# A change to a kernel

A Trainium2 kernel in raw Bass. Each change is traced through the code before it is run; then its result is given, and at the end why.

## The inputs

From the reference program:

~~~python
D_MODEL = 1024
BATCH = 1
SEQ = 512
DEPTH = 2
CHUNK = 64
ROPE_THETA = 10000.0
EPS = 1e-6
NEG = -1e30
N_BRANCH = 3
A_HEADS = 8
A_KV_HEADS = 2
A_HEAD_DIM = 64
A_WINDOW = 128
A_WIN_CHUNKS = A_WINDOW // CHUNK
A_WIDTH = A_HEADS * A_HEAD_DIM
A_KV_WIDTH = A_KV_HEADS * A_HEAD_DIM
B_HEADS = 4
B_KEY_DIM = 64
B_VAL_DIM = 128
B_GATE_RANK = 16
B_GATE_TAU = 16.0
B_KW = B_HEADS * B_KEY_DIM
B_WIDTH = B_HEADS * B_VAL_DIM
C_HEADS = 8
C_Q_RANK = 256
C_KV_RANK = 128
C_NOPE = 64
C_ROPE = 32
C_V = 64
C_WIDTH = C_HEADS * C_V
Q_BLOCK = 128
IN_SIZES = (
    A_WIDTH, A_KV_WIDTH, A_KV_WIDTH, A_WIDTH,
    B_KW, B_KW, B_WIDTH, B_GATE_RANK, B_WIDTH,
    C_Q_RANK, C_KV_RANK, C_ROPE, C_WIDTH,
    N_BRANCH * D_MODEL,
)
IN_WIDTH = sum(IN_SIZES)
kernel_name = "hybrid_swa_gla_mla_gated_merge"
_drawn_inputs = setup_inputs
def setup_inputs(seed: int = 0) -> dict:
    key = jax.random.key(seed)
    ks = jax.random.split(key, 18)
    f32 = jnp.float32
    def nrm(k, shape, scale):
        return jax.random.normal(k, shape, f32) * scale
    return {
        "x": nrm(ks[0], (BATCH, SEQ, D_MODEL), 1.0),
        "norm_g": 1.0 + nrm(ks[1], (DEPTH, D_MODEL), 0.02),
        "w_in": nrm(ks[2], (DEPTH, D_MODEL, IN_WIDTH), D_MODEL ** -0.5),
        "a_sinks": nrm(ks[3], (DEPTH, A_HEADS), 0.5),
        "w_oa": nrm(ks[4], (DEPTH, A_WIDTH, D_MODEL), A_WIDTH ** -0.5),
        "w_alpha": nrm(ks[5], (DEPTH, B_GATE_RANK, B_KW), B_GATE_RANK ** -0.5),
        "b_alpha": nrm(ks[6], (DEPTH, B_KW), 0.1),
        "b_head_g": 1.0 + nrm(ks[7], (DEPTH, B_VAL_DIM), 0.02),
        "w_ob": nrm(ks[8], (DEPTH, B_WIDTH, D_MODEL), B_WIDTH ** -0.5),
        "cq_g": 1.0 + nrm(ks[9], (DEPTH, C_Q_RANK), 0.02),
        "w_uq": nrm(ks[10], (DEPTH, C_Q_RANK, C_HEADS * (C_NOPE + C_ROPE)), C_Q_RANK ** -0.5),
        "ckv_g": 1.0 + nrm(ks[11], (DEPTH, C_KV_RANK), 0.02),
        "w_ukv": nrm(ks[12], (DEPTH, C_KV_RANK, C_HEADS * (C_NOPE + C_V)), C_KV_RANK ** -0.5),
        "w_oc": nrm(ks[13], (DEPTH, C_WIDTH, D_MODEL), C_WIDTH ** -0.5),
        "w_out": nrm(ks[14], (DEPTH, D_MODEL, D_MODEL), D_MODEL ** -0.5),
        "final_g": 1.0 + nrm(ks[15], (D_MODEL,), 0.02),
    }
def setup_inputs(seed=0):
    import zlib
    import numpy as np
    out = dict(_drawn_inputs(seed))
    spreads = {}
    factors = {'norm_g': 2.807,
     'a_sinks': 64.0,
     'b_alpha': 2.679,
     'b_head_g': 6.168,
     'cq_g': 8.0,
     'ckv_g': 8.0,
     'final_g': 8.214}
    for name, (base, spread) in spreads.items():
        noise = np.random.default_rng([zlib.crc32(name.encode()), seed]).standard_normal(out[name].shape)
        drawn = base * np.exp(spread * noise) if base else spread * noise
        out[name] = __import__('jax').numpy.asarray(drawn.astype(out[name].dtype))
    for name, factor in factors.items():
        out[name] = (out[name] * factor).astype(out[name].dtype)
    return out
~~~

## The kernel

This version passes the check below. Parts that the changes do not touch are left out, as marked.

~~~python
from contextlib import ExitStack
import numpy as np
import concourse.bass as bass
from concourse import mybir
F32 = mybir.dt.float32
F32R = mybir.dt.float32r
ALU = mybir.AluOpType
ACT = mybir.ActivationFunctionType
AX_X = mybir.AxisListType.X
DEPTH, D, S, CHUNK, P = 2, 1024, 512, 64, 128
EPS, NEG = 1e-6, -1e30
KT = D // P
TT = S // P
NC = S // CHUNK
A_HEADS, A_KV, A_DH = 8, 2, 64
GROUP = A_HEADS // A_KV
B_HEADS, B_DK, B_DV, B_RANK, B_TAU = 4, 64, 128, 16, 16.0
C_HEADS, C_QR, C_KVR, C_NOPE, C_ROPE, C_V = 8, 256, 128, 64, 32, 64
C_DH = C_NOPE + C_ROPE
A_SCALE, C_SCALE = A_DH ** -0.5, C_DH ** -0.5
BR = 512 // P
PX = 0
PC = [1, 2, 7]
PN1 = [3, 4, 5, 6]
PQA = [8, 9, 13, 14]
PQB = [10, 17]
PN2 = [11, 12, 15, 16]
PG = [18, 34, 53]
PM = [22, 38, 57]
PO = [30, 49, 65]
PUKV, PUQ = 46, 47
PW = 69
PIECES = 77
RAW = HL = 3
LATE = 2
TURN_PARTS, SP_PARTS, ACT_PARTS = 16, 8, 12
WARM = 6
def outputs_of(p):
    if p in PN1 or p in PN2:
        return 0
    if any(o <= p < o + 4 for o in PO):
        return 2
    return {PUKV: 8, PUQ: 3, PUQ + 1: 3}.get(p, 1)
def first_output(p):
    return sum(outputs_of(q) for q in range(p))
def act_reads(p, o):
    return (p == PUKV and o % 2 == 0) or (p, o) == (PUQ, 2) or p == PUQ + 1
def by_act(r):
    return sum(first_output(p) + o < r for p in (PUKV, PUQ, PUQ + 1) for o in range(outputs_of(p)) if act_reads(p, o))
def by_dve(r):
    return r - by_act(r)
def emptied_by(r):
    by_scalar = by_act(r + 1) > by_act(r)
    return not by_scalar, by_scalar
def signals_before(p):
    return sum(max(outputs_of(q), 1) for q in range(p))
def gate_index(p):
    for b in range(3):
        if PG[b] <= p < PG[b] + 4:
            return b, p - PG[b]
        if PM[b] <= p < PM[b] + 8:
            return b, 4 + p - PM[b]
    return None
C_SETS = (((1, 0, 0), (1, 1, 256)), ((0, 0, 0), (2, 0, 128)), ((0, 1, 0), (2, 1, 128)), ((3, 0, 0),), ((3, 1, 0),))
MIXED = (1, 2)
def make_schedule():
    todo = [("begin", 0)]
    def piece(*ps):
        for p in ps:
            for q in range(4):
                todo.append(("quarter", 4 * p + q))
    def half(p, n):
        todo.extend(("quarter", 4 * p + 2 * n + q) for q in range(2))
    def step(*names):
        for name, i in names:
            todo.append((name, i))
# ... lines 77 to 133 left out
    def quarters(n):
        for _ in range(min(n, len(fill))):
            q = fill.pop(0)
            todo.append(("quarter", q))
            g = gate_index(q // 4)
            if q % 4 == 3 and g is not None:
                b, j = g
                todo.append(("tanh", 12 * b + j))
                if 1 <= j < BR:
                    todo.append(("silu", BR * b + j - 1))
                if j == BR - 1:
                    todo.append(("silu", BR * b + j))
    fill = [4 * p + q for p in [*range(PO[0], PO[0] + 4), *range(PG[1], PG[1] + 12)] for q in range(4)]
    def spread(events):
        done = 0
        for at, *steps in events:
            quarters(at - done)
            done = at
            todo.extend(steps)
        quarters(len(fill))
# ... lines 154 to 209 left out
SCHEDULE = make_schedule()
def make_sends():
    ready = [("turn_a", 1), ("turn_a", 3)] + [("turn_c", y) for y in range(len(C_SETS))]
    behind = [("turn_a", 1), ("turn_a", 3), ("turn_c", 0), ("values_a", 0)] + [("value_c", y) for y in range(len(C_SETS) - 2)]
    sends = {}
    for n in range(len(ready)):
        at = max(SCHEDULE.index(ready[n]), SCHEDULE.index(behind[n]))
        quarter = [i for name, i in SCHEDULE[:at] if name == "quarter"][-1] + 1
        sends.setdefault(quarter // 4 + (2 if quarter % 4 < 2 else 3), []).append(n)
    return sends
SENDS = make_sends()
AUX = [s for s in SCHEDULE if s[0] in ("rms", "rstd_nat", "gla_end", "latent", "turn_ab")]
HEAD_ORDER = (0, 2, 1, 3)
G_X, G_BH, G_CQ, G_CKV, SINKS = 0, 8, 9, 11, 12
PARAMS = 20
IDENT, MEMBER = 0, 128
K_TABLE = 130
LATER = 130 + 2 * TT * C_ROPE // 2
CONSTS = LATER + P
class Signal:
    def __init__(self, ctx, nc, name, per_layer, before=0):
        self.sem = ctx.enter_context(nc.semaphore(name))
        self.per_layer, self.before = per_layer, before
    def at(self, layer, n):
        assert n > 0 or self.before > 0, "a wait on a register's value needs it above zero"
        return layer * self.per_layer + (self.before + max(n, 1 - self.before))
def build_hybrid_trunk(nc, x_t, pieces, params, alpha, tables, consts, final_g, out, k_rope_dram):
    with ExitStack() as ctx:
        def sb(name, shape, dt=F32):
            return ctx.enter_context(nc.sbuf_tensor(name, shape, dt))
        def sig(name, per_layer, before=0):
            return Signal(ctx, nc, name, per_layer, before)
        xt = sb("xt", [P, KT, S])
# ... lines 243 to 252 left out
        bank_a = sb("bank_a", [P, 6144])
# ... lines 254 to 257 left out
        work = sb("work", [P, 7, S])
        y_pre = sb("y_pre", [P, S])
        con = sb("con", [P, LATER])
# ... lines 261 to 265 left out
        rstd_nat = sb("rstd_nat", [P, TT])
        decay = sb("decay", [P, 2 * NC])
        neg_sink = sb("neg_sink", [P, A_HEADS])
        top = sb("top", [P, 2, A_HEADS])
        neg_top = sb("neg_top", [P, 2, A_HEADS])
        sink_exp = sb("sink_exp", [P, TT, A_HEADS])
        sums = sb("sums", [P, TT, A_HEADS])
        recip = sb("recip", [P, A_HEADS])
        ones, ident = ones_r[:, :].bitcast(F32), con[:, IDENT:IDENT + P]
        later, member = bank_a[:, 2048:2048 + P], con[:, MEMBER:MEMBER + 32]
        prob = [*(work[:, i, :] for i in range(3)), bank_a[:, 3072:3584]]
        blocks = work[:, 3:7, :].rearrange("p j (k h r) -> p j k h r", k=4, h=GROUP)
        turned = [bank_g[:, 0:2048], bank_g[:, 2048:4096], lat[:, 0:2048].bitcast(F32)]
        turned_a = [t.rearrange("p (c i k a r n) -> p c i k a r n", c=2, i=2, k=4, a=2, r=2) for t in turned]
        turned_o = turned[0].rearrange("p (i a r b q n) -> p a b i r q n", i=4, a=2, r=2, b=2, q=2)
        turned_c = [t.rearrange("p (i k h n) -> p i k h n", i=4, k=4, h=TT) for t in turned]
# ... lines 282 to 293 left out
        sq = [merged[:, 0, :], merged[:, 1, :]]
        sq_sum, ln_ms, ab1, k_rot = merged[:, 2, :], merged[:, 3, :], merged[:, 4, :], merged[0:C_ROPE, 5, :]
        lat_rstd = merged[:, 6, :]
        state = merged[:, 0:4, :].rearrange("p a (c j v) -> p (a c) j v", c=2, j=2)
        o_sq = [merged[:, 4 + b, :] for b in range(4)]
        warm = merged[:, 7, :]
        totals = work[:, 6, 0:256]
        o_nat = prob
        o_pre = [bank_a[:, 2048:2560], bank_a[:, 2560:3072]]
        head_ss, head_ln = sums[:, 0:2, :].rearrange("p a b -> p (a b)"), sums[:, 2:4, :].rearrange("p a b -> p (a b)")
        head_rs, head_tmp = sink_exp[:, 0:2, :].rearrange("p a b -> p (a b)"), sink_exp[:, 2:4, :].rearrange("p a b -> p (a b)")
        cos_r, sin_r = gates[:, 0, :], gates[:, 1, :]
        latent = gates[:, 2:5, :]
        k_ab = gates[:, 5, 0:TT * 48].rearrange("p (t n) -> p t n", t=TT)
        k_prod = gates[:, 5, TT * 48:TT * 112].rearrange("p (i t n) -> p i t n", i=4, t=TT)
        k_cos, k_sin = [con[:, K_TABLE + 64 * i:K_TABLE + 64 * i + 64].rearrange("p (t n) -> p t n", t=TT) for i in range(2)]
        dec = gates[:, 6:8, :].rearrange("p a (t n) -> p (a t) n", t=2)
        soft = gates[:, 8:10, :].rearrange("p a (t n) -> p (a t) n", t=2)
        log_a = gates[:, 10:12, :].rearrange("p a (t n) -> p (a t) n", t=2)
        log_hi, log_lo = (y[:, 0:2, :].rearrange("p a (t n) -> p (a t) n", t=2) for y in (y_hi, y_lo))
        ring = [ctx.enter_context(nc.psum_tensor(f"ring{i}", [P, S], F32)) for i in range(3)]
        quad = ctx.enter_context(nc.psum_tensor("nat", [P, 4, S], F32))
        nat = [quad[:, i, :] for i in range(4)]
        aux = ctx.enter_context(nc.psum_tensor("aux", [P, S], F32))
        o_bank = aux
        nat_gate = quad[:, :, 256:512]
        o_t = o_bank[:, :].rearrange("p (f n) -> p f n", f=BR)
        o_a = [o_t, *(nat[i].rearrange("p (f n) -> p f n", f=BR) for i in range(3))]
        def tokens_of(i, tile):
            if i - TT in MIXED:
                g = i - TT - MIXED[0]
                return tile[:, 2 * g:2 * g + 2, :].rearrange("p f (s r n) -> p s f r n", s=2, r=2)[:, :, :, 0, :]
            t = i if i < TT else C_SETS[i - TT if i == TT else n_sets - 1][0][0]
            return tile[:, 0:BR, t * P:(t + 1) * P]
        def pre_of(i):
            return y_pre[:, :].rearrange("p (s f n) -> p s f n", s=2, f=2) if i - TT in MIXED else \
                y_pre[:, :].rearrange("p (f n) -> p f n", f=BR)
# ... lines 331 to 333 left out
        HEADS = ((0, slice(0, 256)), (1, slice(0, 256)), (0, slice(256, 512)), (1, slice(256, 512)))
# ... lines 335 to 345 left out
        ACT_TILES = KT - LATE
# ... lines 347 to 350 left out
        aux_ready, aux_free = sig("aux_ready", len(AUX)), sig("aux_free", len(AUX), 1)
# ... lines 352 to 356 left out
        rope_out = sig("rope_out", 10)
        k_rope_saved, k_rope_placed = sig("k_rope_saved", 16), sig("k_rope_placed", 64)
        q_rope_placed = sig("q_rope_placed", 256)
        gla_soft = sig("gla_soft", 3)
        later_set, log_hi_set, log_lo_set = sig("later_set", 0), sig("log_hi_set", 1), sig("log_lo_set", 1)
        gate_in, gate_log, decay_in, dec_set = sig("gate_in", 1), sig("gate_log", 1), sig("decay_in", 1), sig("dec_set", 1)
        k_dec_set, v_a_set, v_b_set = sig("k_dec_set", TT), sig("v_a_set", TT), sig("v_b_set", TT)
        v_cleared, v_shifted = sig("v_cleared", 1), sig("v_shifted", 32)
        lat_sq, lat_acc, lat_rs = sig("lat_sq", 3), sig("lat_acc", 1), sig("lat_rs", 2)
        lat_norm, lat_hi_set, lat_lo_set = sig("lat_norm", 3), sig("lat_hi_set", 3), sig("lat_lo_set", 3)
        state_in, state_set = sig("state_in", 4), sig("state_set", 2 * NC)
        read_done, read_sq, head_sum = sig("read_done", 4), sig("read_sq", 4), sig("head_sum", 4)
        head_std, head_nat, head_blocks = sig("head_std", 1), sig("head_nat", 4), sig("head_blocks", 4)
# ... lines 370 to 379 left out
        POOL_PARTS = TURN_PARTS - ACT_PARTS
# ... lines 381 to 392 left out
        HALF = D // 2
# ... lines 394 to 401 left out
        NA = TT * A_KV
        LN_EXP, SQRT = "natural_log_exp_and_others", "sqrt_and_others"
        SETUP = 16 * 4
        block = ctx.enter_context(nc.Block())
        def place_blocks(engine, group, part, placed):
            i, j = divmod(part, 4)
            dst = turned[group if group < 2 else 2 - group % 2]
            engine.dma_start(dst[32 * j:32 * j + 32, S * i:S * i + S],
                             work[32 * i:32 * i + 32, 3 + j, :]).then_inc(placed.sem, 16)
        @block.sync
        def _(sp):
            for j in range(KT):
                sp.dma_start(xt[:, j, :], x_t[:, j, :]).then_inc(x_loaded[j].sem, 16)
                if j == 2:
                    for n in range(2, 4):
                        p, cols = HEADS[n]
                        sp.dma_start(raw[:, p, cols], pieces[p, :, cols]).then_inc(head_loaded[n].sem, 16)
                elif j in (3, 4):
                    sp.dma_start(raw[:, j - 3, 512:1024], pieces[j - 3, :, 512:1024]).then_inc(raw_loaded[j - 3].sem, 16)
# ... lines 421 to 427 left out
            for n in range(RAW + 1, DEPTH * PIECES):
# ... lines 429 to 451 left out
                for group in SENDS.get(p, ()):
                    sp.wait_ge(blocks_set.sem, blocks_set.at(layer, 4 * group + 4))
                    if group < 2:
                        sp.wait_ge(y_pre_set.sem, y_pre_set.at(layer, B_HEADS))
                    elif group > 2:
                        sp.wait_ge(value_done.sem, value_done.at(layer, TT + group - 3))
# ... lines 458 to 467 left out
                if layer == DEPTH - 1 and p == PW + 4:
                    sp.wait_ge(merge_lo.sem, merge_lo.at(layer, KT))
                    sp.dma_start(gain, final_g).then_inc(gain_loaded.sem, 16)
                sp.wait_ge(lo_split.sem, n - RAW + 1)
                sp.dma_start(raw[:, n % RAW, :], pieces[n]).then_inc(raw_loaded[n % RAW].sem, 16)
            for t in range(TT):
                sp.wait_ge(scaled_dve.sem, t + 1)
# ... lines 475 to 481 left out
        def _(pe):
            def project(layer, quarter):
# ... lines 484 to 502 left out
                for n in range(lo, hi):
                    o, k, kw = jobs[n]
                    if natural:
                        bank = nat[o]
                        start, stop = k == 0, k == KT - 1
                        if start:
                            if p in PN2:
                                pe.wait_ge(k_dec_set.sem, k_dec_set.at(layer, o + 1))
                                pe.wait_ge(v_a_set.sem, v_a_set.at(layer, o + 1))
                            elif o == 0:
                                pe.wait_ge(o_read.sem, o_read.at(layer, 0))
                        dst = bank[:, 0:width]
                        wv = slice(kw * width, (kw + 1) * width)
                        ops = [(act_hi[:, k, o * P:(o + 1) * P], whi[:, wv]),
                               (act_lo[:, k, o * P:(o + 1) * P], whi[:, wv]),
# ... lines 518 to 553 left out
                    elif p in PO and n == 0:
                        pe.wait_ge(y_lo_set.sem, y_lo_set.at(layer, BR * (PO.index(p) + 1)))
                    for i, (stationary, moving) in enumerate(ops):
                        mm = pe.matmul(dst, stationary, moving, start=start and i == 0, stop=stop and i == 2)
# ... lines 558 to 563 left out
                def row_tile(p, k, t, bank):
                    slot, ts = (layer * PIECES + p) % HL, slice(t * P, (t + 1) * P)
                    cols = slice(k % 2 * HALF, k % 2 * HALF + HALF)
                    pe.matmul(bank, act_hi[:, k, ts], w_hi[:, slot, cols], start=k == 0, stop=False)
                    pe.matmul(bank, act_lo[:, k, ts], w_hi[:, slot, cols], start=False, stop=False)
                    return pe.matmul(bank, act_hi[:, k, ts], w_lo[:, slot, cols], start=False, stop=k == KT - 1)
# ... lines 570 to 617 left out
            def aux_bank(layer, u):
                pe.wait_ge(aux_free.sem, aux_free.at(layer, u))
            def value_a(i, bank):
                for h in range(A_KV):
                    for c in range(2):
                        for r in range(2):
                            out_view = bank[r * 64:r * 64 + 64, 2 * h:2 * h + 2, c * 64:c * 64 + 64]
                            mm = pe.matmul(out_view.rearrange("p a (i n) -> p a i n", i=2),
                                           (v_as, v_a)[c][:, i, h * A_DH:(h + 1) * A_DH],
                                           turned_a[i // 2][:, c, :, 2 * (i % 2) + h, :, r, :].rearrange("p i a n -> p a i n"),
                                           start=True, stop=True)
                return mm
# ... lines 630 to 635 left out
            for layer in range(DEPTH):
                u = 0
                for name, i in SCHEDULE:
# ... lines 639 to 674 left out
                        pe.wait_ge(later_set.sem, 1)
                        pe.wait_ge(log_lo_set.sem, log_lo_set.at(layer, 1))
                        for t in range(TT):
                            pe.matmul(nat_gate[:, t, :], later_r[:, :], log_hi[:, t, :], start=True, stop=False)
                            mm = pe.matmul(nat_gate[:, t, :], later_r[:, :], log_lo[:, t, :], start=False, stop=True)
                        mm.then_inc(decay_in.sem, 1)
                    elif name == "gla_end":
                        aux_bank(layer, u)
                        if i == 0:
                            for t in range(TT):
                                mm = pe.matmul(aux[32 * t:32 * t + 32, 0:256], member, log_a[:, t, :], start=True, stop=True)
                        else:
                            for j in range(2):
                                mm = pe.transpose(aux[:, j * P:(j + 1) * P], totals[:, j * P:(j + 1) * P], ident)
                    elif name == "latent":
                        aux_bank(layer, u)
                        pe.wait_ge(lat_sq_lo.sem, lat_sq_lo.at(layer, i + 1))
                        pe.matmul(aux[:, :], ones_r[:, :], lat_hi[:, 2 * i, :], start=True, stop=False)
                        mm = pe.matmul(aux[:, :], ones_r[:, :], lat_lo[:, 2 * i, :], start=False, stop=True)
                    elif name == "gla_state":
# ... lines 695 to 705 left out
                    elif name == "gla_read":
                        pe.wait_ge(state_set.sem, state_set.at(layer, 2 * NC))
                        for t in range(TT):
                            for pair in range(2):
# ... lines 710 to 777 left out
        def _(act):
            def split_hi(layer, p):
                n = layer * PIECES + p
                act.wait_ge(raw_loaded[n % RAW].sem, 16 * (n // RAW + 1))
                act.wait_ge(proj_done.sem, proj_done.at(layer, signals_before(p - HL + 1) if p >= HL else p - HL + 1))
                nc.scalar.activation(w_hi[:, n % HL, :], raw[:, n % RAW, :], ACT.Copy).then_inc(hi_split.sem, 1)
            def rms_of(layer, u, place, dst, n, tmp):
                act.wait_ge(aux_ready.sem, aux_ready.at(layer, u + 1))
                nc.scalar.activation(tmp, aux[:, :], ACT.Ln, scale=1.0 / n, bias=eps[:, 0:1]).then_inc(log_set.sem, 1)
                act.wait_ge(log_set.sem, log_set.at(layer, place + 1))
                nc.scalar.activation(dst, tmp, ACT.Exp, scale=-0.5).then_inc(rough_set.sem, 1)
            def std_of(layer, u, dst, n):
                act.wait_ge(aux_ready.sem, aux_ready.at(layer, u + 1))
                nc.scalar.activation(dst, aux[:, :], ACT.Sqrt, scale=1.0 / n, bias=eps[:, 0:1]).then_inc(aux_free.sem, 1)
            def square(layer, n, buffer_used=True):
                if buffer_used:
                    act.wait_ge(x_acc.sem, x_acc.at(layer, n - 2))
                nc.scalar.activation(sq[n % 2], xt[:, (n - 1 - LATE) % KT, :], ACT.Square).then_inc(x_sq.sem, 1)
# ... lines 796 to 801 left out
            def split_x(layer, j):
                act.wait_ge(proj_free.sem, proj_free.at(layer, j + 1 - KT))
                if j < 6:
                    act.wait_ge(act_used.sem, act_used.at(layer, j // 2 - 2))
                elif j == 6:
                    act.wait_ge(proj_done.sem, proj_done.at(layer, 0))
                nc.scalar.activation(act_hi[:, j, :], xt[:, j, :], ACT.Copy,
                                     scale=par_all[:, layer, G_X + j:G_X + j + 1]).then_inc(x_hi.sem, 1)
            def head_hi_part(n):
                p, cols = HEADS[n]
                act.wait_ge(head_loaded[n].sem, 16)
                nc.scalar.activation(w_hi[:, p, cols], raw[:, p, cols], ACT.Copy).then_inc(head_hi.sem, 1)
# ... lines 814 to 829 left out
            for layer in range(DEPTH):
                u = 0
                for name, i in SCHEDULE:
# ... lines 833 to 837 left out
                    elif name == "quarter" and i % 4 == 3:
# ... lines 839 to 863 left out
                            act.wait_ge(aux_free.sem, aux_free.at(layer, AUX.index(("rstd_nat", 0)) + 1))
# ... lines 865 to 873 left out
                        if p >= PO[2] and p < PO[2] + 4:
                            for o in range(2):
                                j = 2 * (p - PO[2]) + o
                                act.wait_ge(merged_set.sem, merged_set.at(layer, KT + j + 1))
                                nc.scalar.activation(act_hi[:, j, :], merged[:, j, :], ACT.Copy,
                                                     scale=0.5).then_inc(merge_hi.sem, 1)
                        if layer + 1 < DEPTH and PW < p <= PW + KT - LATE:
                            act.wait_ge(proj_free.sem, proj_free.at(layer, by_dve(first_output(p))))
# ... lines 882 to 887 left out
                        if p == PQB[0]:
# ... lines 889 to 891 left out
                            act.dma_start(v_as[64:128, :, :], v_a[0:64, :, :]).then_inc(v_shifted.sem, 16)
                            act.wait_ge(aux_free.sem, aux_free.at(layer, AUX.index(("turn_ab", 0)) + 1))
                            act.dma_start(k_rope_dram, k_rot).then_inc(k_rope_saved.sem, 16)
                    elif name == "early":
                        act.wait_ge(x_acc.sem, x_acc.at(layer, LATE))
                        for n in range(2):
                            act.wait_ge(proj_free.sem, proj_free.at(layer, by_dve(first_output(PC[n]) + 1)))
                            nc.scalar.activation(sq[n], latent[:, n, :], ACT.Square).then_inc(lat_sq.sem, 1)
                    elif name == "turn_ab":
                        act.wait_ge(aux_ready.sem, aux_ready.at(layer, u + 1))
                        act.wait_ge(ones_row.sem, ones_row.at(layer, 1))
                        nc.scalar.activation(ab1[32:32 + B_RANK, :], aux[32:32 + B_RANK, :],
                                             ACT.Copy).then_inc(ab_turned.sem, 1)
                        nc.scalar.activation(k_rot, aux[0:C_ROPE, :], ACT.Copy).then_inc(aux_free.sem, 1)
                    elif name == "tanh":
                        b, j = divmod(i, 12)
# ... lines 908 to 911 left out
                    elif name == "sum_split":
                        act.wait_ge(x_acc.sem, x_acc.at(layer, LATE))
                        nc.scalar.activation(lat_hi[:, 1, :], sq_sum, ACT.Copy).then_inc(sum_hi.sem, 1)
                    elif name == "rms":
                        nc.scalar.preload_act_table_set(LN_EXP)
                        rms_of(layer, u, 0, rstd[:, :], D, ln_ms)
                    elif name == "gla_gate":
                        act.wait_ge(gate_in.sem, gate_in.at(layer, 1))
                        nc.scalar.activation(soft, nat_gate, ACT.Abs).then_inc(gla_soft.sem, 1)
                        act.wait_ge(gla_soft.sem, gla_soft.at(layer, 1))
                        nc.scalar.activation(soft, soft, ACT.Exp, scale=-1.0).then_inc(gla_soft.sem, 1)
                        act.wait_ge(gla_soft.sem, gla_soft.at(layer, 2))
                        nc.scalar.activation(soft, soft, ACT.Ln, bias=1.0).then_inc(gla_soft.sem, 1)
                        if layer == 0:
                            act.wait_ge(setup_loaded.sem, SETUP)
                            nc.scalar.activation(later_r[:, :], later, ACT.Copy).then_inc(later_set.sem, 1)
                        act.wait_ge(gate_log.sem, gate_log.at(layer, 1))
                        nc.scalar.activation(log_hi, log_a, ACT.Copy).then_inc(log_hi_set.sem, 1)
                    elif name == "gla_decay":
                        act.wait_ge(decay_in.sem, decay_in.at(layer, 1))
                        nc.scalar.activation(dec, nat_gate, ACT.Exp).then_inc(dec_set.sem, 1)
                    elif name == "gla_end":
                        act.wait_ge(aux_ready.sem, aux_ready.at(layer, u + 1))
                        if i == 0:
                            nc.scalar.activation(totals, aux[:, 0:256], ACT.Copy).then_inc(aux_free.sem, 1)
                        else:
                            for j in range(2):
                                one = nc.scalar.activation(decay[:, NC * j:NC * j + NC].rearrange("p (t c) -> p t c", t=TT),
                                                           aux[:, j * P:(j + 1) * P].rearrange("p (t m) -> p t m", t=TT)[:, :, 0:2],
                                                           ACT.Exp)
                            one.then_inc(aux_free.sem, 1)
                    elif name == "latent":
                        if i == 1:
                            act.wait_ge(lat_norm.sem, lat_norm.at(layer, 2))
                        rms_of(layer, u, 1 + i, lat_rstd, (C_QR, C_KVR)[i], ln_ms)
                    elif name == "latent_hi":
                        for n in ((0, 1), (2,))[i]:
                            act.wait_ge(lat_norm.sem, lat_norm.at(layer, n + 1))
                            nc.scalar.activation(lat_hi[:, n, :], latent[:, n, :], ACT.Copy).then_inc(lat_hi_set.sem, 1)
                    elif name == "gla_read":
                        act.wait_ge(read_done.sem, read_done.at(layer, 4))
# ... lines 953 to 955 left out
                    elif name == "gla_norm":
                        nc.scalar.preload_act_table_set(LN_EXP)
                        act.wait_ge(head_sum.sem, head_sum.at(layer, 4))
                        nc.scalar.activation(head_ln, head_ss, ACT.Ln, scale=1.0 / B_DV, bias=eps[:, 0:1]).then_inc(log_set.sem, 1)
                        act.wait_ge(log_set.sem, log_set.at(layer, 4))
                        nc.scalar.activation(head_rs, head_ln, ACT.Exp, scale=-0.5).then_inc(rough_set.sem, 1)
                    elif name == "gla_hi":
                        h = HEAD_ORDER[i]
                        act.wait_ge(y_pre_set.sem, y_pre_set.at(layer, i + 1))
                        nc.scalar.activation(y_hi[:, h, :], o_pre[i % 2], ACT.Copy).then_inc(y_hi_set.sem, 1)
                    elif name == "score_a":
                        for qt in (2 * i, 2 * i + 1):
# ... lines 968 to 971 left out
                            for g in range(A_KV):
                                k = 2 * (qt % 2) + g
                                for hh in range(GROUP):
                                    h = GROUP * g + hh
                                    one = nc.scalar.activation(prob[k][:, hh * P:(hh + 1) * P],
                                                               nat[k][:, hh * P:(hh + 1) * P], ACT.Exp, scale=A_SCALE,
                                                               bias=neg_top[:, qt % 2, h:h + 1],
                                                               accum_out=sums[:, qt, h:h + 1])
                                one.then_inc(exp_done.sem, 1)
                    elif name == "score_c":
                        for a in range(4):
# ... lines 983 to 985 left out
                            for n, (qt, g, col) in enumerate(C_SETS[i]):
                                keys = slice(col, col + (qt + 1) * P)
                                one = nc.scalar.activation(prob[a][:, keys], nat[a][:, keys], ACT.Exp, scale=C_SCALE,
                                                           bias=neg_top[:, i % 2, 4 * n + a:4 * n + a + 1],
                                                           accum_out=sums[:, qt, 4 * g + a:4 * g + a + 1])
                            one.then_inc(exp_done.sem, 1)
                    elif name == "gla_send":
                        act.wait_ge(head_blocks.sem, head_blocks.at(layer, 4))
# ... lines 994 to 1049 left out
        def _(dve):
            def add_square(layer, n):
                dve.wait_ge(x_sq.sem, x_sq.at(layer, n))
                add(layer, n)
            def add(layer, n):
                if n == LATE + 1:
                    nc.vector.tensor_copy(sq_sum, sq[n % 2]).then_inc(x_acc.sem, 1)
                else:
                    dve.wait_ge(x_acc.sem, x_acc.at(layer, n - 1))
                    nc.vector.tensor_tensor(sq_sum, sq_sum, sq[n % 2], ALU.add).then_inc(x_acc.sem, 1)
            def refine(layer, u, place, y, n):
                dve.wait_ge(rough_set.sem, rough_set.at(layer, place + 1))
                nc.vector.tensor_tensor(y_pre[:, :], y, y, ALU.mult).then_inc(newton.sem, 1)
                dve.wait_ge(newton.sem, newton.at(layer, 2 * place + 1))
                nc.vector.scalar_tensor_tensor(y_pre[:, :], aux[:, :], n * EPS, y_pre[:, :], ALU.add,
                                               ALU.mult).then_inc(aux_free.sem, 1)
                dve.wait_ge(aux_free.sem, aux_free.at(layer, u + 1))
                nc.vector.tensor_scalar(y_pre[:, :], y_pre[:, :], -0.5 / n, 1.5, ALU.mult,
                                        ALU.add).then_inc(newton.sem, 1)
                dve.wait_ge(newton.sem, newton.at(layer, 2 * place + 2))
                return nc.vector.tensor_tensor(y, y_pre[:, :], y, ALU.mult)
            def split_lo(layer, p):
                if p >= PIECES:
                    layer, p = layer + 1, p - PIECES
                if layer < DEPTH:
                    dve.wait_ge(hi_split.sem, hi_split.at(layer, p + 1))
                    n = layer * PIECES + p
                    nc.vector.tensor_tensor(w_lo[:, n % HL, :], raw[:, n % RAW, :], w_hi[:, n % HL, :].bitcast(F32),
                                            ALU.subtract).then_inc(lo_split.sem, 1)
            def evacuated(layer, p, n=1):
                dve.wait_ge(proj_done.sem, proj_done.at(layer, signals_before(p) + n))
            def gate_branch(layer, i):
                dve.wait_ge(silu_set.sem, silu_set.at(layer, BR * (2 + i // TT)))
                if i > 0:
                    dve.wait_ge(y_lo_set.sem, y_lo_set.at(layer, BR + i))
                out = o_a[i] if i < TT else o_t
                if i - TT in MIXED:
                    out = out.rearrange("p (s f) n -> p s f n", s=2)
                return nc.vector.tensor_tensor(pre_of(i), out, tokens_of(i, gates), ALU.mult)
# ... lines 1089 to 1093 left out
            def split_x(layer, j):
                dve.wait_ge(x_hi.sem, x_hi.at(layer, j + 1))
                nc.vector.scalar_tensor_tensor(act_lo[:, j, :], xt[:, j, :], par_all[:, layer, G_X + j:G_X + j + 1],
                                               act_hi[:, j, :].bitcast(F32), ALU.mult,
                                               ALU.subtract).then_inc(x_lo.sem, 1)
            def head_lo_half(p, cols):
                return nc.vector.tensor_tensor(w_lo[:, p, cols], raw[:, p, cols], w_hi[:, p, cols].bitcast(F32), ALU.subtract)
# ... lines 1101 to 1114 left out
            def add_first_rows():
                dve.wait_ge(rows_placed.sem, 16 * 16)
                for t in range(TT):
                    nc.vector.tensor_tensor(out_first[:, t, :], nat[t], x_rows[:, t, 0:HALF], ALU.add).then_inc(rows_added.sem, 1)
            def gain_first_rows():
                dve.wait_ge(gain_loaded.sem, 16)
                for t in range(TT):
                    dve.wait_ge(rows_sq.sem, t + 1)
                    nc.vector.tensor_tensor(out_first[:, t, :], out_first[:, t, :], gain[:, 0, :],
                                            ALU.mult).then_inc(rows_gained.sem, 1)
                nc.vector.tensor_scalar(row_bias, row_ss[:, :, 0], 1.0 / D, EPS, ALU.mult, ALU.add).then_inc(rows_bias.sem, 1)
# ... lines 1126 to 1139 left out
            for layer in range(DEPTH):
                u = 0
                for name, i in SCHEDULE:
# ... lines 1143 to 1185 left out
                    elif name == "k_dec":
                        dve.wait_ge(dec_set.sem, dec_set.at(layer, 1))
                        for t in range(TT):
                            dve.wait_ge(v_a_set.sem, v_a_set.at(layer, t + 1))
                            nc.vector.scalar_tensor_tensor(k_dec[:, t, :], nat[t][:, 0:256], rstd_nat[:, t:t + 1],
                                                           dec[:, t, :], ALU.mult, ALU.mult).then_inc(k_dec_set.sem, 1)
                    elif name == "rstd_nat":
                        dve.wait_ge(aux_ready.sem, aux_ready.at(layer, u + 1))
                        nc.vector.tensor_copy(rstd_nat[:, :], aux[:, :].rearrange("p (t n) -> p t n", t=TT)[:, :, 0]
                                              ).then_inc(aux_free.sem, 1)
                    elif name == "gla_gate":
                        for n, squares in enumerate((sq_sum, sq[0])):
# ... lines 1198 to 1203 left out
                    elif name == "log_lo":
                        dve.wait_ge(log_hi_set.sem, log_hi_set.at(layer, 1))
                        nc.vector.tensor_tensor(log_lo, log_a, log_hi.bitcast(F32), ALU.subtract).then_inc(log_lo_set.sem, 1)
                    elif name == "latent_norm":
                        refine(layer, AUX.index(("latent", i)), 1 + i, lat_rstd, (C_QR, C_KVR)[i]).then_inc(lat_rs.sem, 1)
                        dve.wait_ge(lat_rs.sem, lat_rs.at(layer, i + 1))
                        for n in ((0, 1), (2,))[i]:
# ... lines 1211 to 1214 left out
                        for n in ((0, 1), (2,))[i]:
                            dve.wait_ge(lat_hi_set.sem, lat_hi_set.at(layer, n + 1))
                            nc.vector.tensor_tensor(lat_lo[:, n, :], latent[:, n, :], lat_hi[:, n, :].bitcast(F32),
                                                    ALU.subtract).then_inc(lat_lo_set.sem, 1)
                    elif name == "gla_state":
                        dve.wait_ge(state_in.sem, state_in.at(layer, TT))
                        dve.wait_ge(aux_free.sem, aux_free.at(layer, AUX.index(("gla_end", 1)) + 1))
                        for c in range(NC):
                            for j in range(2):
                                col = c // 4 * 256 + j * P
                                new = nat[2 * (c // 2 % 2) + c % 2][:, col:col + P]
                                if c == 0:
                                    nc.vector.tensor_copy(state[:, 0, j, :], new).then_inc(state_set.sem, 1)
# ... lines 1228 to 1264 left out
                    elif name == "gla_out":
# ... lines 1266 to 1272 left out
                        for t in range(TT):
                            pre, gate = (x[:, t * P:t * P + P].rearrange("p (i n) -> p i n", i=4) for x in (o_pre[i % 2], gates[:, h, :]))
                            one = nc.vector.scalar_tensor_tensor(pre, turned_o[:, t // 2, t % 2, :, h % 2, h // 2, :],
                                                                 par_all[:, layer, G_BH:G_BH + 1], gate, ALU.mult, ALU.mult)
                        one.then_inc(y_pre_set.sem, 1)
                    elif name == "gla_lo":
                        h = HEAD_ORDER[i]
# ... lines 1280 to 1407 left out
                            dve.wait_ge(aux_free.sem, aux_free.at(layer, AUX.index(("rstd_nat", 0)) + 1))
# ... lines 1409 to 1490 left out
ROWS_ORDER = [P * j + 32 * b + c for b in range(4) for j in range(KT) for c in range(32)]
# ... lines 1492 to 1495 left out
    def put(layer, p, w, cols, tiles=None):
        w = w[:, cols].reshape(-1, P, len(cols))
        w = w if tiles is None else w[tiles]
        out[layer, p, :, :w.shape[0] * w.shape[2]] = w.transpose(1, 0, 2).reshape(P, -1)
# ... lines 1500 to 1537 left out
def rotary_tables():
    out = np.zeros((P, 4, S), np.float32)
    pos = np.arange(S, dtype=np.float32)
    for n, dim in enumerate((A_DH, C_ROPE)):
        inv = (10000.0 ** (-np.arange(0, dim, 2) / dim)).astype(np.float32)
        ang = (inv[:, None] * pos[None, :]).astype(np.float32)
        reps = P // len(inv)
        out[:, 2 * n] = np.tile(np.cos(ang), (reps, 1))
        out[:, 2 * n + 1] = np.tile(np.sin(ang), (reps, 1))
    return out
def constant_table():
    t = np.arange(P)
    same = t[:, None] // CHUNK == t[None, :] // CHUNK
    out = np.zeros((P, CONSTS), np.float32)
    out[:, IDENT:IDENT + P] = np.eye(P)
    out[:, LATER:LATER + P] = (same & (t[:, None] > t[None, :])) / B_TAU
    inv = (10000.0 ** (-np.arange(0, C_ROPE, 2) / C_ROPE)).astype(np.float32)
    ang = (np.arange(S, dtype=np.float32).reshape(TT, P).T[:, :, None] * inv).astype(np.float32)
    out[:, K_TABLE:K_TABLE + 64] = np.cos(ang).reshape(P, 64)
    out[:, K_TABLE + 64:K_TABLE + 128] = np.sin(ang).reshape(P, 64)
    out[:, MEMBER:MEMBER + 2] = (t[:, None] // CHUNK == np.arange(2)[None, :]) / B_TAU
    return out
def kernel(x, norm_g, w_in, a_sinks, w_oa, w_alpha, b_alpha, b_head_g, w_ob, cq_g, w_uq, ckv_g, w_ukv, w_oc, w_out,
           final_g):
    import concourse.bacc as bacc
    from concourse.bass_utils import run_bass_kernel_spmd
    (x, norm_g, w_in, a_sinks, w_oa, w_alpha, b_alpha, b_head_g, w_ob, cq_g, w_uq, ckv_g, w_ukv, w_oc, w_out,
     final_g) = (np.asarray(a) for a in (x, norm_g, w_in, a_sinks, w_oa, w_alpha, b_alpha, b_head_g, w_ob, cq_g, w_uq,
                                         ckv_g, w_ukv, w_oc, w_out, final_g))
    params = np.zeros((P, DEPTH, PARAMS), x.dtype)
    for l in range(DEPTH):
        params[:, l, G_X:G_X + KT] = norm_g[l].reshape(KT, P).T
        params[:, l, G_BH] = b_head_g[l]
        params[:, l, G_CQ:G_CQ + 2] = cq_g[l].reshape(2, P).T
        params[:, l, G_CKV] = ckv_g[l]
        params[:, l, SINKS:SINKS + A_HEADS] = a_sinks[l][None, :]
    rows = np.zeros((P, DEPTH, B_HEADS * B_DK), x.dtype)
    rows[32:32 + B_RANK] = w_alpha.transpose(1, 0, 2)
    rows[32 + B_RANK] = b_alpha
    arrays = {
        "x_t": np.ascontiguousarray(x[0].T.reshape(KT, P, S).transpose(1, 0, 2)),
        "pieces": pack_pieces(w_in, w_oa, w_ob, w_oc, w_uq, w_ukv, w_out),
        "params": params,
        "alpha": rows,
        "tables": rotary_tables(),
        "consts": constant_table(),
        "final_gain": np.ascontiguousarray(np.broadcast_to(final_g[ROWS_ORDER].reshape(2, D // 2), (P, 2, D // 2))),
    }
    nc = bacc.Bacc("TRN2", target_bir_lowering=False, num_devices=1, dynamic_dma_scratch_size=1024)
    aps = [nc.dram_tensor(name, a.shape, mybir.dt.from_np(a.dtype), kind="ExternalInput").ap()
           for name, a in arrays.items()]
    out = nc.dram_tensor("out", (TT, P, D), F32, kind="ExternalOutput").ap()
    k_rope_dram = nc.dram_tensor("k_rope_dram", (C_ROPE, S), F32, kind="Internal").ap()
    build_hybrid_trunk(nc, *aps, out, k_rope_dram)
    r = run_bass_kernel_spmd(nc, [arrays], core_ids=[0])
    got = r.results[0]["out"].reshape(S, 4, KT, 32)
    return np.ascontiguousarray(got.transpose(0, 2, 1, 3).reshape(S, D))[None]
~~~

## The check

Each version is built for the chip and then run in the instruction-level simulator with its race detector on. The run must end, and the outputs must be finite and agree with the reference within bounds. A version can fail by a data race, a semaphore race, a deadlock, NaN or inf, wrong values, a read of memory that it has not written, or a refusal by the build. The simulator fills memory that was never written with NaN and refuses most reads of bytes that still belong to an earlier tile. The race detector takes semaphore waits and drains, with what follows from them, as order. Queue order serves between TensorE's matmuls and transposes, except in the row-tile case below; on another engine it does not order a compute instruction's write after an earlier compute instruction's read, whatever the distance. It also counts as data races, when nothing orders them, two engines on one PSUM bank and 32-partition quadrant, reads included; two matmuls from different row tiles of one tiling mode into one bank and quadrant; and two Pool instructions in which different Q7 cores both read or both write the same 16 partitions, the cores being counted from each operand's start partition. A wait on an engine's compute instruction covers its earlier compute instructions. Most reads of SBUF or PSUM bytes last written under another tensor's name are refused, padding included.

## Change 1, to the kernel above

~~~diff
--- before.py
+++ after.py
@@ -218,11 +218,11 @@
         sends.setdefault(quarter // 4 + (2 if quarter % 4 < 2 else 3), []).append(n)
     return sends
 SENDS = make_sends()
-AUX = [s for s in SCHEDULE if s[0] in ("rms", "rstd_nat", "gla_end", "latent", "turn_ab")]
+AUX = [s for s in SCHEDULE if s[0] in ("rms", "rstd_nat", "latent", "turn_ab")]
 HEAD_ORDER = (0, 2, 1, 3)
 G_X, G_BH, G_CQ, G_CKV, SINKS = 0, 8, 9, 11, 12
 PARAMS = 20
-IDENT, MEMBER = 0, 128
+IDENT, KEEP = 0, 128
 K_TABLE = 130
 LATER = 130 + 2 * TT * C_ROPE // 2
 CONSTS = LATER + P
@@ -233,7 +233,7 @@
     def at(self, layer, n):
         assert n > 0 or self.before > 0, "a wait on a register's value needs it above zero"
         return layer * self.per_layer + (self.before + max(n, 1 - self.before))
-def build_hybrid_trunk(nc, x_t, pieces, params, alpha, tables, consts, final_g, out, k_rope_dram):
+def build_hybrid_trunk(nc, x_t, pieces, params, alpha, tables, consts, final_g, out, k_rope_dram, ends_dram):
     with ExitStack() as ctx:
         def sb(name, shape, dt=F32):
             return ctx.enter_context(nc.sbuf_tensor(name, shape, dt))
@@ -272,7 +272,7 @@
         sums = sb("sums", [P, TT, A_HEADS])
         recip = sb("recip", [P, A_HEADS])
         ones, ident = ones_r[:, :].bitcast(F32), con[:, IDENT:IDENT + P]
-        later, member = bank_a[:, 2048:2048 + P], con[:, MEMBER:MEMBER + 32]
+        later, keep = bank_a[:, 2048:2048 + P], con[:, KEEP:KEEP + 1]
         prob = [*(work[:, i, :] for i in range(3)), bank_a[:, 3072:3584]]
         blocks = work[:, 3:7, :].rearrange("p j (k h r) -> p j k h r", k=4, h=GROUP)
         turned = [bank_g[:, 0:2048], bank_g[:, 2048:4096], lat[:, 0:2048].bitcast(F32)]
@@ -297,7 +297,6 @@
         state = merged[:, 0:4, :].rearrange("p a (c j v) -> p (a c) j v", c=2, j=2)
         o_sq = [merged[:, 4 + b, :] for b in range(4)]
         warm = merged[:, 7, :]
-        totals = work[:, 6, 0:256]
         o_nat = prob
         o_pre = [bank_a[:, 2048:2560], bank_a[:, 2560:3072]]
         head_ss, head_ln = sums[:, 0:2, :].rearrange("p a b -> p (a b)"), sums[:, 2:4, :].rearrange("p a b -> p (a b)")
@@ -309,6 +308,7 @@
         k_cos, k_sin = [con[:, K_TABLE + 64 * i:K_TABLE + 64 * i + 64].rearrange("p (t n) -> p t n", t=TT) for i in range(2)]
         dec = gates[:, 6:8, :].rearrange("p a (t n) -> p (a t) n", t=2)
         soft = gates[:, 8:10, :].rearrange("p a (t n) -> p (a t) n", t=2)
+        ends = soft
         log_a = gates[:, 10:12, :].rearrange("p a (t n) -> p (a t) n", t=2)
         log_hi, log_lo = (y[:, 0:2, :].rearrange("p a (t n) -> p (a t) n", t=2) for y in (y_hi, y_lo))
         ring = [ctx.enter_context(nc.psum_tensor(f"ring{i}", [P, S], F32)) for i in range(3)]
@@ -360,6 +360,7 @@
         gla_soft = sig("gla_soft", 3)
         later_set, log_hi_set, log_lo_set = sig("later_set", 0), sig("log_hi_set", 1), sig("log_lo_set", 1)
         gate_in, gate_log, decay_in, dec_set = sig("gate_in", 1), sig("gate_log", 1), sig("decay_in", 1), sig("dec_set", 1)
+        ends_set, ends_saved, ends_placed = sig("ends_set", 1), sig("ends_saved", 32), sig("ends_placed", 32)
         k_dec_set, v_a_set, v_b_set = sig("k_dec_set", TT), sig("v_a_set", TT), sig("v_b_set", TT)
         v_cleared, v_shifted = sig("v_cleared", 1), sig("v_shifted", 32)
         lat_sq, lat_acc, lat_rs = sig("lat_sq", 3), sig("lat_acc", 1), sig("lat_rs", 2)
@@ -508,6 +509,7 @@
                         if start:
                             if p in PN2:
                                 pe.wait_ge(k_dec_set.sem, k_dec_set.at(layer, o + 1))
+                                pe.wait_ge(ends_set.sem, ends_set.at(layer, 1))
                                 pe.wait_ge(v_a_set.sem, v_a_set.at(layer, o + 1))
                             elif o == 0:
                                 pe.wait_ge(o_read.sem, o_read.at(layer, 0))
@@ -678,14 +680,6 @@
                             pe.matmul(nat_gate[:, t, :], later_r[:, :], log_hi[:, t, :], start=True, stop=False)
                             mm = pe.matmul(nat_gate[:, t, :], later_r[:, :], log_lo[:, t, :], start=False, stop=True)
                         mm.then_inc(decay_in.sem, 1)
-                    elif name == "gla_end":
-                        aux_bank(layer, u)
-                        if i == 0:
-                            for t in range(TT):
-                                mm = pe.matmul(aux[32 * t:32 * t + 32, 0:256], member, log_a[:, t, :], start=True, stop=True)
-                        else:
-                            for j in range(2):
-                                mm = pe.transpose(aux[:, j * P:(j + 1) * P], totals[:, j * P:(j + 1) * P], ident)
                     elif name == "latent":
                         aux_bank(layer, u)
                         pe.wait_ge(lat_sq_lo.sem, lat_sq_lo.at(layer, i + 1))
@@ -929,17 +923,18 @@
                         nc.scalar.activation(log_hi, log_a, ACT.Copy).then_inc(log_hi_set.sem, 1)
                     elif name == "gla_decay":
                         act.wait_ge(decay_in.sem, decay_in.at(layer, 1))
-                        nc.scalar.activation(dec, nat_gate, ACT.Exp).then_inc(dec_set.sem, 1)
+                        nc.scalar.activation(dec, nat_gate, ACT.Exp, scale=keep).then_inc(dec_set.sem, 1)
+                        nc.scalar.activation(ends, nat_gate, ACT.Exp).then_inc(ends_set.sem, 1)
                     elif name == "gla_end":
-                        act.wait_ge(aux_ready.sem, aux_ready.at(layer, u + 1))
                         if i == 0:
-                            nc.scalar.activation(totals, aux[:, 0:256], ACT.Copy).then_inc(aux_free.sem, 1)
+                            act.wait_ge(ends_set.sem, ends_set.at(layer, 1))
+                            for c in range(2):
+                                act.dma_start(ends_dram[:, c:c + 1, :].rearrange("t c n -> c t n"), ends[CHUNK * c + CHUNK - 1:CHUNK * c + CHUNK, :, :]).then_inc(ends_saved.sem, 16)
                         else:
+                            act.wait_ge(ends_saved.sem, ends_saved.at(layer, 32))
                             for j in range(2):
-                                one = nc.scalar.activation(decay[:, NC * j:NC * j + NC].rearrange("p (t c) -> p t c", t=TT),
-                                                           aux[:, j * P:(j + 1) * P].rearrange("p (t m) -> p t m", t=TT)[:, :, 0:2],
-                                                           ACT.Exp)
-                            one.then_inc(aux_free.sem, 1)
+                                act.dma_start(decay[:, NC * j:NC * j + NC],
+                                              ends_dram[:, :, j * P:(j + 1) * P].rearrange("t c p -> p (t c)"), allow_slow_non_contiguous=True).then_inc(ends_placed.sem, 16)
                     elif name == "latent":
                         if i == 1:
                             act.wait_ge(lat_norm.sem, lat_norm.at(layer, 2))
@@ -1218,7 +1213,7 @@
                                                     ALU.subtract).then_inc(lat_lo_set.sem, 1)
                     elif name == "gla_state":
                         dve.wait_ge(state_in.sem, state_in.at(layer, TT))
-                        dve.wait_ge(aux_free.sem, aux_free.at(layer, AUX.index(("gla_end", 1)) + 1))
+                        dve.wait_ge(ends_placed.sem, ends_placed.at(layer, 32))
                         for c in range(NC):
                             for j in range(2):
                                 col = c // 4 * 256 + j * P
@@ -1551,11 +1546,13 @@
     out = np.zeros((P, CONSTS), np.float32)
     out[:, IDENT:IDENT + P] = np.eye(P)
     out[:, LATER:LATER + P] = (same & (t[:, None] > t[None, :])) / B_TAU
+    for c in range(2):
+        out[t // CHUNK == c, LATER + CHUNK * c + CHUNK - 1] = 1 / B_TAU
     inv = (10000.0 ** (-np.arange(0, C_ROPE, 2) / C_ROPE)).astype(np.float32)
     ang = (np.arange(S, dtype=np.float32).reshape(TT, P).T[:, :, None] * inv).astype(np.float32)
     out[:, K_TABLE:K_TABLE + 64] = np.cos(ang).reshape(P, 64)
     out[:, K_TABLE + 64:K_TABLE + 128] = np.sin(ang).reshape(P, 64)
-    out[:, MEMBER:MEMBER + 2] = (t[:, None] // CHUNK == np.arange(2)[None, :]) / B_TAU
+    out[:, KEEP] = t % CHUNK != CHUNK - 1
     return out
 def kernel(x, norm_g, w_in, a_sinks, w_oa, w_alpha, b_alpha, b_head_g, w_ob, cq_g, w_uq, ckv_g, w_ukv, w_oc, w_out,
            final_g):
@@ -1588,7 +1585,8 @@
            for name, a in arrays.items()]
     out = nc.dram_tensor("out", (TT, P, D), F32, kind="ExternalOutput").ap()
     k_rope_dram = nc.dram_tensor("k_rope_dram", (C_ROPE, S), F32, kind="Internal").ap()
-    build_hybrid_trunk(nc, *aps, out, k_rope_dram)
+    ends_dram = nc.dram_tensor("ends_dram", (TT, 2, B_HEADS * B_DK), F32, kind="Internal").ap()
+    build_hybrid_trunk(nc, *aps, out, k_rope_dram, ends_dram)
     r = run_bass_kernel_spmd(nc, [arrays], core_ids=[0])
     got = r.results[0]["out"].reshape(S, 4, KT, 32)
     return np.ascontiguousarray(got.transpose(0, 2, 1, 3).reshape(S, D))[None]
~~~

### Trace

1. Hunks in order.
- `AUX` loses both "gla_end" entries; `len(AUX)`, per-layer counts of `aux_ready`/`aux_free`, and the `AUX.index` values of "latent" shrink.
- `MEMBER` becomes `KEEP` = column 128 of `con`; `keep` is `[128, 1]`.
- New argument `ends_dram`, shape (4, 2, 256) fp32, Internal.
- `totals` is removed; `ends = soft` (`gates[:, 8:10, :]`, viewed `[128, 4, 256]`).
- New semaphores `ends_set` (1 per layer), `ends_saved` (32), `ends_placed` (32).
- TensorE waits on `ends_set` before PN2 pieces start into `nat[o]`.
- TensorE "gla_end" block removed (`aux` matmuls and transposes).
- ScalarE "gla_decay": `dec` gets `scale=keep`; a second Exp writes `ends`.
- ScalarE "gla_end": DMAs `ends` rows 63 and 127 to `ends_dram`, then `ends_dram` to `decay`.
- VectorE "gla_state" waits on `ends_placed`.
- `later` columns 63 and 127 filled with 1/16; `KEEP` column set.

2. Values. The matmul gives `nat_gate[m, t, n]` = sum over k of `later[k, m] * log[k, t, n]`. Column 63 was all zero, since no k in 0..63 exceeds 63. It is now 1/16 for k = 0..63, so row 63 is the total of chunk 0 over 16; row 127 likewise for k = 64..127. This is the sum `member` produced. `keep` is 0 at partitions 63 and 127, so `dec` there is exp(0) = 1, as before; elsewhere the scale is 1. Old `decay[p, 8j + 2t + c]` = exp(total[t, c, 128j + p]). New: `ends_dram[t, c, 128j + p]` under "t c p -> p (t c)" lands at column 8j + 2t + c. For t = 3, c = 1, j = 1 that is column 15, the last of `[P, 16]`. The values agree.

3. Operands. `keep` is an fp32 SBUF `[128, 1]` pointer, legal as a scale. `con` has 258 columns, so 128 is inside. The first DMA pairs `[1, 4, 256]` with `[1, 4, 256]`, partition from dim 0 alone (start 63 or 127), last dim contiguous. In the second, t steps 512 and c steps 256, so (t c) merges; 128 × 8 single-element descriptors make 64 per engine, far below the limit. `later_set` follows `setup_loaded` on ScalarE, and `decay_in` follows `later_set`; which loads `setup_loaded` counts is left out.

4. Counts. `ends_set`: 1 in layer 0, 2 in layer 1, and `at(1, 1)` = 2. `ends_saved`: two DMAs of 16, waits at 32 and 64, each the full count. Layer 1's increments are issued after ScalarE's own wait at 32. `ends_placed`: waits at 32 and 64 on VectorE. Layer 1's increments follow `decay_in` of layer 1, whose chain runs through `log_lo_set` from VectorE, later than its layer 0 wait. No mixed count can meet a wait. The lines that advance `u` and increment `aux_ready` are left out; the printed `aux_ready`/`aux_free` uses for "gla_end" are removed on TensorE, ScalarE and VectorE together.

5. PSUM. The new read of `nat_gate` covers columns 256:512 of all four `quad` banks, all quadrants. Who else touches those banks at that time?
- TensorE PN2 writes: closed by `pe.wait_ge(ends_set.sem, ends_set.at(layer, 1))`.
- VectorE "k_dec" reads `nat[t][:, 0:256]`, the same banks. Its waits are `dve.wait_ge(dec_set.sem, ...)` and `dve.wait_ge(v_a_set.sem, v_a_set.at(layer, t + 1))`.

`dec_set` fires at the end of the first Exp; the second Exp is issued right behind it and is not covered. The Trainium skill, "PSUM — Partial Sum Buffer", states that a ScalarE read and a VectorE read of one bank and quadrant collide even at disjoint columns.

6. Does `v_a_set` close it? Its increment is in omitted lines. The printed lines give this much. `nat_gate` occupies columns 256:512 and k columns 0:256. The wait on `v_a_set` is issued per t, immediately before reading bank t, and VectorE writes `k_dec`, not `v_a`. That fits a ScalarE copy of v out of `nat[t]` that "k_dec" must avoid by bank. Where that copy sits on ScalarE decides the matter. If it follows "gla_decay", the wait covers the `ends` Exp, because a wait on an engine's compute instruction covers its earlier compute instructions. If it precedes, the pair is unordered. TensorE waits on `k_dec_set`, `v_a_set` and now `ends_set` separately; `k_dec_set` at o + 1 already implies `v_a_set` at o + 1, so the wait on `v_a_set` is redundant by habit and proves no placement. No printed line places `v_a_set` after the new Exp; the gap stays open, with `dec_set` as the only printed ordering, and it fires one instruction early.

7. Write of `ends` over `soft`. Earlier readers: ScalarE's own chain, and the VectorE reader in "gla_gate" that forms `log_a` (left out). `act.wait_ge(gate_log.sem, ...)` precedes "gla_decay" and covers VectorE up to `log_a`; `decay_in` follows `log_lo_set`, later still. Closed.

8. The DMA read of `ends`, and the next writer of `gates[:, 8:10, :]`. The read is done at `ends_saved` 32, waited for on ScalarE at "gla_end" 1. Tanh steps that write `gates[:, 8:10, :]` follow gate pieces from 18 on, and write on ScalarE or behind it. The position of "gla_end" 1 is left out; VectorE's "gla_state" needed it before, and `ends_placed` follows `ends_saved`. No printed writer falls between.

9. `decay` across layers. Layer 1's DMA overwrites what layer 0's "gla_state" read. The old write had `aux_ready`; the new one has ScalarE's `gate_log` wait of layer 1, on a later VectorE instruction. Covered. `ends_dram` in layer 1 is rewritten after the layer 0 read, known complete through `ends_placed`, then `gate_log`.

10. Removed waits. `aux_bank` for "gla_end" and the `aux_ready` wait on ScalarE go. The old matmul read `log_a` on TensorE; that reader disappears, which relaxes constraints. The remaining `aux` users still chain through `aux_free` by index. The `aux_ready` wait also told ScalarE that TensorE had passed earlier work; no printed line depends on it.

11. Weighing. Values, counts, shapes and the SBUF and DRAM hazards close. The remaining fault is the second ScalarE read of the four `quad` banks against VectorE's "k_dec" reads of `nat[0]` to `nat[3]`, released by `dec_set` while that read is next in the queue. Only an unseen placement of `v_a_set` could order them, and no printed line does. The forecast is a PSUM bank conflict reported as a data race in layer 0 at "k_dec".

Verdict before the run: it fails with a data race (chance of passing: 42 in 100).

### Result

The version failed with a data race.

~~~text
PsumBankConflict: PSUM bank conflict (core 0): DVE READ(nat) and the earlier Activation READ(nat) both use PSUM bank 3, partitions 0-31, and nothing orders them: the earlier instruction is Activation instruction #56 and engine DVE is only synchronized with Activation instructions through #55.
Prior Instruction I-5714 : ACT Activation out=[dt.float32@gates_set+4096:[[6144, 128], [1, 1024]]] in=[dt.float32@nat_set+256:[[2048, 128], [512, 4], [1, 256]], 0, 1, 0] func=ActivationFunctionType.Exp  update:S[ends_set]++1
Current Instruction I-7177 : DVE TensorScalarPtr wait:S[v_a_set]>=1 out=[dt.float32@bank_g_set:[[4096, 128], [1, 256]]] in=[dt.float32@nat_set:[[2048, 128], [1, 256]], dt.float32@rstd_nat_set:[[4, 128], [1, 1]], dt.float32@gates_set+3072:[[6144, 128], [1, 256]]] op0=AluOpType.mult reverse0=False op1=AluOpType.mult reverse1=False apply_transpose=False is_tensor_scalar_addr=False is_scalar_tensor_tensor=True is_tensor_tensor_scan=False negate_second_output=False  update:S[k_dec_set]++1
~~~

## Trying a fix

Steps 5, 6 and 11 found it: Activation #56 is the `ends` Exp, and bank 3 is `nat[0]`, which "k_dec" reads. `dec_set` covers only #55, and `v_a_set` adds no later order. VectorE needs `ends_set` before its first `nat` read.

~~~diff
--- before.py
+++ after.py
@@ -1181,4 +1181,5 @@
                     elif name == "k_dec":
                         dve.wait_ge(dec_set.sem, dec_set.at(layer, 1))
+                        dve.wait_ge(ends_set.sem, ends_set.at(layer, 1))
                         for t in range(TT):
                             dve.wait_ge(v_a_set.sem, v_a_set.at(layer, t + 1))
~~~

The wait stands before the loop over t, so all four bank reads follow the `ends` Exp. Its values are 1 and 2, and layer 1's increment follows `gate_log` from a later VectorE instruction, so no count can mix. No cycle arises, since the Exp needs nothing from "k_dec". The remaining risk is a hidden fault in the `ends_dram` round trip or a left-out writer of `gates`; the traced waits make that less likely. Chance of passing: 83 in 100.

The patched version passed the check.

The run confirms that a VectorE wait on `ends_set` before "k_dec" closes the conflict, and no second fault showed; the patched version was not run on a chip. It cures the fault and keeps the whole change. "k_dec" gives up only its unsafe overlap with the second Exp. The waits on `dec_set` there and on `ends_set` in TensorE's PN2 branch are now implied by other waits; dropping them was not tested.

## Why change 1 failed

The deciding rule is that two engines may not use one PSUM bank and quadrant unordered, even for two reads at disjoint columns. The Trainium skill, "PSUM — Partial Sum Buffer", states it, and the check counts it as a data race.

In the kernel before the change, "gla_decay" had one read of `nat_gate`, and that read itself incremented `dec_set`. The unchanged wait on `dec_set` in "k_dec" therefore covered every `nat_gate` read of that step.

A chip could be harmed too (not run). `dec_set` can release VectorE just as ScalarE starts the second read, and the page reports `PSUM_COLLISION`, status 1004 and mostly wrong read data for such overlaps.

The trace in hindsight. Step 5 decided it, and its claim that `dec_set` leaves the second Exp uncovered holds.

Step 6 rested on a guess, that `v_a_set` comes from a ScalarE copy of v. The message settles the doubt without naming that producer: the wait on it gives VectorE no order behind the second Exp.

Steps 3 (`setup_loaded`), 4 (`u`, `aux_ready`), 7 (the VectorE reader of `soft`) and 8 (tanh targets, schedule position) rested on left-out lines. The patched version keeps those accesses, and the check accepted them. The trace named no second fault, and the run showed none.

To carry over. When an engine gains another access to a PSUM bank, check that every other engine's access to that bank and quadrant is ordered before it or after it, even where the columns are disjoint and both engines only read. A wait on the engine's earlier access does not cover the new one.
